# Layer-0 start-up reordered: statistics and normalisation spread over the grouped projection, first gate projection overlapped with emptying the grouped PSUM banks

A Trainium2 kernel in Tile, reviewed for correctness before it was run.

## The reference

~~~python
import math
import jax, jax.numpy as jnp
from jax import lax
import numpy as np
D_MODEL = 2048
BATCH = 1
SEQ = 512
DEPTH = 2
GRID_W = 64
CTX_LEN = 256
D_MIX = D_MODEL
MLA_V = 128
MLA_NOPE = 128
MLA_ROPE = 64
MLA_W = D_MIX // 2
MLA_HEADS = MLA_W // MLA_V
MLA_Q_RANK = 512
MLA_KV_RANK = 256
MLA_SCALE = (MLA_NOPE + MLA_ROPE) ** -0.5
MLA_QB = 128
LRU_W = D_MIX // 4
LRU_BLOCKS = 8
LRU_BW = LRU_W // LRU_BLOCKS
LRU_CONV = 4
LRU_C = 8.0
RET_HEADS = 4
RET_DH = 128
RET_W = RET_HEADS * RET_DH
RET_CHUNK = 128
RET_K_SCALE = RET_DH ** -0.5
ROPE_BASE = 10000.0
LN_EPS = 1e-5
RMS_EPS = 1e-6
ALPHA = (2 * DEPTH) ** 0.25
BETA = (8 * DEPTH) ** -0.25
SPLITS = (MLA_Q_RANK, MLA_KV_RANK, MLA_ROPE, MLA_W,
          LRU_W, LRU_W,
          RET_W, RET_W, RET_W, RET_W)
MIX_IN = sum(SPLITS)
kernel_name = 'hybrid_mla_rglru_retention_dit'
def layer_norm(x, g=None, b=None):
    xf = x.astype(jnp.float32)
    mu = jnp.mean(xf, axis=-1, keepdims=True)
    var = jnp.mean(jnp.square(xf - mu), axis=-1, keepdims=True)
    y = (xf - mu) * lax.rsqrt(var + LN_EPS)
    if g is not None:
        y = y * g.astype(jnp.float32) + b.astype(jnp.float32)
    return y.astype(x.dtype)
def rms_norm(x, g):
    xf = x.astype(jnp.float32)
    y = xf * lax.rsqrt(jnp.mean(jnp.square(xf), axis=-1, keepdims=True) + RMS_EPS)
    return (y * g.astype(jnp.float32)).astype(x.dtype)
def split_cols(u):
    offsets = np.cumsum(SPLITS)[:-1].tolist()
    return jnp.split(u, offsets, axis=-1)
def ada_mod(cond, w, b):
    m = jax.nn.silu(cond) @ w + b
    return jnp.split(m, 3, axis=-1)
def axial_rope_tables(rows, dim, dtype):
    row = jnp.repeat(jnp.arange(rows, dtype=jnp.float32), GRID_W)
    col = jnp.tile(jnp.arange(GRID_W, dtype=jnp.float32), rows)
    quarter = dim // 4
    inv = ROPE_BASE ** (-jnp.arange(quarter, dtype=jnp.float32) / quarter)
    ang = jnp.stack([row[:, None] * inv, col[:, None] * inv], axis=1)
    return jnp.cos(ang).astype(dtype), jnp.sin(ang).astype(dtype)
def apply_rope(x, cos, sin):
    shp = x.shape
    xr = x.reshape(shp[:-1] + (2, 2, shp[-1] // 4))
    if x.ndim == 4:
        cos, sin = cos[:, None], sin[:, None]
    x1, x2 = xr[..., 0, :], xr[..., 1, :]
    out = jnp.stack([x1 * cos - x2 * sin, x2 * cos + x1 * sin], axis=-2)
    return out.reshape(shp)
def mla_queries(q_lat, g, w_uq):
    B, T, _ = q_lat.shape
    q = (rms_norm(q_lat, g) @ w_uq).reshape(B, T, MLA_HEADS, MLA_NOPE + MLA_ROPE)
    return q[..., :MLA_NOPE], q[..., MLA_NOPE:]
def mla_kv(kv_lat, g, w_ukv):
    B, T, _ = kv_lat.shape
    kv = (rms_norm(kv_lat, g) @ w_ukv).reshape(B, T, MLA_HEADS, MLA_NOPE + MLA_V)
    return kv[..., :MLA_NOPE], kv[..., MLA_NOPE:]
def mla_scores(qn, qr, kn, kr):
    return jnp.einsum('bqhd,bkhd->bhqk', qn, kn) + jnp.einsum('bqhd,bkd->bhqk', qr, kr)
def softmax_attend(s, v):
    p = jax.nn.softmax(s.astype(jnp.float32) * MLA_SCALE, axis=-1).astype(v.dtype)
    return jnp.einsum('bhqk,bkhd->bqhd', p, v)
def mla_latent(qn, qr, kn_all, kr_all, v_all):
    B, T = qn.shape[:2]
    nb = T // MLA_QB
    def to_blocks(a):
        return a.reshape((B, nb, MLA_QB) + a.shape[2:]).swapaxes(0, 1)
    def block(args):
        bqn, bqr = args
        return softmax_attend(mla_scores(bqn, bqr, kn_all, kr_all), v_all)
    o = lax.map(block, (to_blocks(qn), to_blocks(qr)))
    return o.swapaxes(0, 1).reshape(B, T, MLA_W)
def mla_mixer(q_lat, kv_lat, k_rope, gate, q_lat_c, kv_lat_c, k_rope_c, gate_c,
              q_norm_g, kv_norm_g, w_uq, w_ukv, cos, sin, need_ctx_out):
    kn_c, v_c = mla_kv(kv_lat_c, kv_norm_g, w_ukv)
    kn, v = mla_kv(kv_lat, kv_norm_g, w_ukv)
    kr = apply_rope(k_rope, cos, sin)
    qn, qr = mla_queries(q_lat, q_norm_g, w_uq)
    qr = apply_rope(qr, cos, sin)
    kn_all = jnp.concatenate([kn_c, kn], axis=1)
    kr_all = jnp.concatenate([k_rope_c, kr], axis=1)
    v_all = jnp.concatenate([v_c, v], axis=1)
    y = mla_latent(qn, qr, kn_all, kr_all, v_all) * jax.nn.silu(gate)
    yc = None
    if need_ctx_out:
        B, L = q_lat_c.shape[:2]
        qn_c, qr_c = mla_queries(q_lat_c, q_norm_g, w_uq)
        o_c = softmax_attend(mla_scores(qn_c, qr_c, kn_c, k_rope_c), v_c)
        yc = o_c.reshape(B, L, MLA_W) * jax.nn.silu(gate_c)
    return y, yc
def short_conv(x, w, b):
    T = x.shape[1]
    left = LRU_CONV // 2
    xp = jnp.pad(x, ((0, 0), (left, LRU_CONV - 1 - left), (0, 0)))
    return sum(xp[:, k:k + T] * w[k] for k in range(LRU_CONV)) + b
def block_diag(x, w, b):
    B, T, _ = x.shape
    y = jnp.einsum('btgi,gij->btgj', x.reshape(B, T, LRU_BLOCKS, LRU_BW), w)
    return y.reshape(B, T, LRU_W) + b
def rglru_coeffs(x, w_r, b_r, w_i, b_i, lam):
    r = jax.nn.sigmoid(block_diag(x, w_r, b_r))
    i = jax.nn.sigmoid(block_diag(x, w_i, b_i))
    log_a = -LRU_C * r * jax.nn.softplus(-lam)
    a = jnp.exp(log_a)
    return a, jnp.sqrt(-jnp.expm1(2.0 * log_a)) * (i * x)
def _lin_combine(e1, e2):
    a1, b1 = e1
    a2, b2 = e2
    return a1 * a2, a2 * b1 + b2
def linear_scan(a, b, h0, reverse):
    if reverse:
        b = b.at[:, -1].add(a[:, -1] * h0)
    else:
        b = b.at[:, 0].add(a[:, 0] * h0)
    _, h = lax.associative_scan(_lin_combine, (a, b), axis=1, reverse=reverse)
    return h
def rglru_mixer(x_lat, gate, x_ctx, gate_c, conv_w, conv_b, w_r, b_r, w_i, b_i, lam, need_ctx_out):
    xl = short_conv(x_lat, conv_w, conv_b)
    xc = short_conv(x_ctx, conv_w, conv_b)
    outs, outs_c = [], []
    for d, reverse in ((0, False), (1, True)):
        a_c, b_c = rglru_coeffs(xc, w_r[d], b_r[d], w_i[d], b_i[d], lam[d])
        h_c = linear_scan(a_c, b_c, jnp.zeros_like(xc[:, 0]), reverse)
        h_c_last = h_c[:, 0] if reverse else h_c[:, -1]
        a, b = rglru_coeffs(xl, w_r[d], b_r[d], w_i[d], b_i[d], lam[d])
        outs.append(linear_scan(a, b, h_c_last, reverse))
        outs_c.append(h_c)
    y = (outs[0] + outs[1]) * jax.nn.silu(gate)
    yc = (outs_c[0] + outs_c[1]) * jax.nn.silu(gate_c) if need_ctx_out else None
    return y, yc
def retention_dir(q, k, v, log_g, r0, include_diag):
    B, T, H, dk = q.shape
    nc = T // RET_CHUNK
    qc = q.reshape(B, nc, RET_CHUNK, H, dk)
    kc = k.reshape(B, nc, RET_CHUNK, H, dk)
    vc = v.reshape(B, nc, RET_CHUNK, H, v.shape[-1])
    idx = jnp.arange(RET_CHUNK, dtype=jnp.float32)
    diff = idx[:, None] - idx[None, :]
    mask = diff >= 0 if include_diag else diff > 0
    decay = jnp.where(mask[None], jnp.exp(jnp.where(mask, diff, 0.0)[None] * log_g[:, None, None]), 0.0)
    decay = decay.astype(q.dtype)
    s = jnp.einsum('bcqhd,bckhd->bchqk', qc, kc) * decay
    inner = jnp.einsum('bchqk,bckhe->bcqhe', s, vc)
    zeta = jnp.exp((RET_CHUNK - 1 - idx)[:, None] * log_g[None]).astype(q.dtype)
    xi = jnp.exp((idx + 1)[:, None] * log_g[None]).astype(q.dtype)
    g_chunk = jnp.exp(RET_CHUNK * log_g).astype(q.dtype)[:, None, None]
    kv_chunk = jnp.einsum('bckhd,kh,bckhe->bchde', kc, zeta, vc)
    def step(r, kv):
        return g_chunk * r + kv, r
    _, r_prev = lax.scan(step, r0, kv_chunk.swapaxes(0, 1))
    cross = jnp.einsum('bcqhd,qh,cbhde->bcqhe', qc, xi, r_prev)
    return (inner + cross).reshape(B, T, H, v.shape[-1])
def retention_ctx_state(k, v, log_g, reverse):
    L = k.shape[1]
    pos = jnp.arange(L, dtype=jnp.float32)
    expo = pos if reverse else (L - 1 - pos)
    w = jnp.exp(expo[:, None] * log_g[None]).astype(k.dtype)
    return jnp.einsum('blhd,lh,blhe->bhde', k, w, v)
def bidir_retention(q, k, v, log_g, r_f, r_b):
    flip = lambda a: jnp.flip(a, axis=1)
    fwd = retention_dir(q, k, v, log_g[0], r_f, True)
    bwd = flip(retention_dir(flip(q), flip(k), flip(v), log_g[1], r_b, False))
    return fwd + bwd
def head_norm(o):
    B, T = o.shape[:2]
    return layer_norm(o).reshape(B, T, RET_W)
def retention_mixer(q, k, v, gate, q_c, k_c, v_c, gate_c, decay_raw, cos, sin, need_ctx_out):
    log_g = jax.nn.log_sigmoid(decay_raw.astype(jnp.float32))
    heads = lambda a: a.reshape(a.shape[0], a.shape[1], RET_HEADS, RET_DH)
    q = apply_rope(heads(q), cos, sin)
    k = apply_rope(heads(k), cos, sin) * RET_K_SCALE
    v = heads(v)
    kc = heads(k_c) * RET_K_SCALE
    vc = heads(v_c)
    r_f = retention_ctx_state(kc, vc, log_g[0], False)
    r_b = retention_ctx_state(kc, vc, log_g[1], True)
    y = head_norm(bidir_retention(q, k, v, log_g, r_f, r_b)) * jax.nn.silu(gate)
    yc = None
    if need_ctx_out:
        zeros = jnp.zeros_like(r_f)
        yc = head_norm(bidir_retention(heads(q_c), kc, vc, log_g, zeros, zeros)) * jax.nn.silu(gate_c)
    return y, yc
def setup_inputs(seed: int = 0) -> dict:
    key = jax.random.key(seed)
    ks = jax.random.split(key, 22)
    f32 = jnp.float32
    nrm = lambda k, shape, s: jax.random.normal(k, shape, f32) * s
    L = DEPTH
    u = jax.random.uniform(ks[17], (L, 2, LRU_W), f32, 0.9, 0.999)
    a0 = u ** (1.0 / LRU_C)
    lru_lambda = jnp.log(a0) - jnp.log1p(-a0)
    gamma0 = 1.0 - 2.0 ** (-5.0 - jnp.arange(RET_HEADS, dtype=f32))
    ret_decay = jnp.log(gamma0) - jnp.log1p(-gamma0) + nrm(ks[18], (L, 2, RET_HEADS), 0.05)
    return {
        'x': nrm(ks[0], (BATCH, SEQ, D_MODEL), 1.0),
        'c': nrm(ks[1], (BATCH, D_MODEL), 1.0),
        'ctx': nrm(ks[2], (BATCH, CTX_LEN, D_MODEL), 1.0),
        'c_ctx': nrm(ks[3], (D_MODEL,), 1.0),
        'w_ada': nrm(ks[4], (L, D_MODEL, 3 * D_MODEL), 0.5 * D_MODEL ** -0.5),
        'b_ada': nrm(ks[5], (L, 3 * D_MODEL), 0.02),
        'w_in': nrm(ks[6], (L, D_MODEL, MIX_IN), D_MODEL ** -0.5),
        'mla_q_norm_g': 1.0 + nrm(ks[7], (L, MLA_Q_RANK), 0.02),
        'mla_kv_norm_g': 1.0 + nrm(ks[8], (L, MLA_KV_RANK), 0.02),
        'mla_w_uq': nrm(ks[9], (L, MLA_Q_RANK, MLA_HEADS * (MLA_NOPE + MLA_ROPE)), MLA_Q_RANK ** -0.5),
        'mla_w_ukv': nrm(ks[10], (L, MLA_KV_RANK, MLA_HEADS * (MLA_NOPE + MLA_V)), MLA_KV_RANK ** -0.5),
        'lru_conv_w': nrm(ks[11], (L, LRU_CONV, LRU_W), LRU_CONV ** -0.5),
        'lru_conv_b': nrm(ks[12], (L, LRU_W), 0.02),
        'lru_w_r': nrm(ks[13], (L, 2, LRU_BLOCKS, LRU_BW, LRU_BW), LRU_BW ** -0.5),
        'lru_b_r': nrm(ks[14], (L, 2, LRU_W), 0.02),
        'lru_w_i': nrm(ks[15], (L, 2, LRU_BLOCKS, LRU_BW, LRU_BW), LRU_BW ** -0.5),
        'lru_b_i': nrm(ks[16], (L, 2, LRU_W), 0.02),
        'lru_lambda': lru_lambda,
        'ret_decay': ret_decay,
        'w_out': nrm(ks[19], (L, D_MIX, D_MODEL), BETA * D_MIX ** -0.5),
        'ln_g': 1.0 + nrm(ks[20], (L, D_MODEL), 0.02),
        'ln_b': nrm(ks[21], (L, D_MODEL), 0.02),
    }
def reference(x, c, ctx, c_ctx, w_ada, b_ada, w_in, mla_q_norm_g, mla_kv_norm_g, mla_w_uq, mla_w_ukv,
              lru_conv_w, lru_conv_b, lru_w_r, lru_b_r, lru_w_i, lru_b_i, lru_lambda, ret_decay,
              w_out, ln_g, ln_b):
    rows = x.shape[1] // GRID_W
    cos_m, sin_m = axial_rope_tables(rows, MLA_ROPE, x.dtype)
    cos_r, sin_r = axial_rope_tables(rows, RET_DH, x.dtype)
    h = layer_norm(x)
    hc = layer_norm(ctx)
    for l in range(DEPTH):
        need_ctx_out = l < DEPTH - 1
        sh, sc, gt = ada_mod(c, w_ada[l], b_ada[l])
        shc, scc, gtc = ada_mod(c_ctx, w_ada[l], b_ada[l])
        u = split_cols((h * (1.0 + sc[:, None]) + sh[:, None]) @ w_in[l])
        uc = split_cols((hc * (1.0 + scc) + shc) @ w_in[l])
        y_mla, yc_mla = mla_mixer(u[0], u[1], u[2], u[3], uc[0], uc[1], uc[2], uc[3],
                                  mla_q_norm_g[l], mla_kv_norm_g[l], mla_w_uq[l], mla_w_ukv[l],
                                  cos_m, sin_m, need_ctx_out)
        y_lru, yc_lru = rglru_mixer(u[4], u[5], uc[4], uc[5], lru_conv_w[l], lru_conv_b[l],
                                    lru_w_r[l], lru_b_r[l], lru_w_i[l], lru_b_i[l], lru_lambda[l],
                                    need_ctx_out)
        y_ret, yc_ret = retention_mixer(u[6], u[7], u[8], u[9], uc[6], uc[7], uc[8], uc[9],
                                        ret_decay[l], cos_r, sin_r, need_ctx_out)
        y = jnp.concatenate([y_mla, y_lru, y_ret], axis=-1) @ w_out[l]
        h_new = layer_norm(ALPHA * h + gt[:, None] * y, ln_g[l], ln_b[l])
        if need_ctx_out:
            yc = jnp.concatenate([yc_mla, yc_lru, yc_ret], axis=-1) @ w_out[l]
            hc = layer_norm(ALPHA * hc + gtc * yc, ln_g[l], ln_b[l])
        h = h_new
    return h
_drawn_inputs = setup_inputs
def setup_inputs(seed=0):
    import zlib
    import numpy as np
    out = dict(_drawn_inputs(seed))
    spreads = {}
    factors = {'ctx': 3.165,
     'b_ada': 3.589,
     'mla_q_norm_g': 8.0,
     'mla_kv_norm_g': 8.0,
     'mla_w_uq': 8.0,
     'mla_w_ukv': 3.19,
     'lru_conv_b': 5.293,
     'lru_w_r': 3.268,
     'lru_b_r': 21.718,
     'lru_b_i': 8.0,
     'ret_decay': 21.992}
    for name, (base, spread) in spreads.items():
        noise = np.random.default_rng([zlib.crc32(name.encode()), seed]).standard_normal(out[name].shape)
        drawn = base * np.exp(spread * noise) if base else spread * noise
        out[name] = __import__('jax').numpy.asarray(drawn.astype(out[name].dtype))
    for name, factor in factors.items():
        out[name] = (out[name] * factor).astype(out[name].dtype)
    return out
~~~

## The kernel before

This version passed the check below.

Parts that the change does not touch are left out, as marked.

~~~python
import math
from contextlib import ExitStack
import numpy as np
import concourse.bacc as bacc
import concourse.bass as bass
import concourse.tile as tile
from concourse import bass_utils, mybir
from concourse._compat import with_exitstack
F32 = mybir.dt.float32
F32R = mybir.dt.float32r
AF = mybir.ActivationFunctionType
OP = mybir.AluOpType
AX = mybir.AxisListType
P = 128
D = 2048
NK = D // P
DEPTH = 2
T_LAT = 512
T_CTX = 256
GRID_W = 64
ALPHA = (2 * DEPTH) ** 0.25
LN_EPS = 1e-5
RMS_EPS = 1e-6
MLA_SCALE = (128 + 64) ** -0.5
RET_SCALE = 128 ** -0.5
ROPE_BASE = 10000.0
TX = 1408
LATE = 8
EARLY = (5, 6)
SPLIT = 7
POOL = (1, 3, 4, 6, 7)
SLACK = [1.9, 0.3, -0.3, -0.5, 2.5]
RING = (15, 15, 15, 15, 13, 10, 8, 8)
KEEP = {"l": 10, "c": 4}
WHOLE = {3: (0, 1), 4: (2,), 5: (3,), 6: (4,), 7: (5, 6)}
RANK = (2, 1, 0, 3)
ROOM = 1.8
URGENT = 1.5
NT = {"l": T_LAT, "c": T_CTX}
OFF = {"l": 0, "c": 512}
YORD = [8, 9, 10, 11, 12, 13, 14, 15, 0, 1, 2, 3, 4, 5, 6, 7]
PAR = {}
# ... lines 43 to 47 left out
NPAR = _n
RET_PERM = np.array([(m // 32) * 64 + b * 32 + m % 32
# ... lines 50 to 71 left out
def hybrid_kernel(ctx: ExitStack, tc: tile.TileContext, a, out_l):
    nc = tc.nc
    ep = ctx.enter_context
    cst = ep(tc.tile_pool(name="cst", bufs=1))
    wst = ep(tc.tile_pool(name="wst", bufs=3))
    whl = ep(tc.tile_pool(name="whl", bufs=5))
    adp = ep(tc.tile_pool(name="adp", bufs=3))
    bigp = ep(tc.tile_pool(name="bigp", bufs=2))
    lp = ep(tc.tile_pool(name="lp", bufs=48))
    cp = ep(tc.tile_pool(name="cp", bufs=50))
    smp = ep(tc.tile_pool(name="smp", bufs=2))
    psA = ep(tc.tile_pool(name="psA", bufs=2, space=bass.MemoryType.PSUM))
    psB = ep(tc.tile_pool(name="psB", bufs=4, space=bass.MemoryType.PSUM))
    dr = ep(tc.tile_pool(name="dr", bufs=1, space=bass.MemoryType.DRAM))
# ... lines 86 to 88 left out
    def LT(dt=F32):
        return lp.tile([P, 512], dt, name=nm("L"), tag="L")
    def CT(dt=F32):
        return cp.tile([P, 256], dt, name=nm("C"), tag="C")
    def ST(s, dt=F32):
        return LT(dt) if s == "l" else CT(dt)
    def BIG():
        return bigp.tile([P, 1552], F32, name=nm("big"), tag="big")
    def SM(w, tag, bufs=2):
        return smp.tile([P, w], F32, name=nm(tag), tag=tag, bufs=bufs)
# ... lines 99 to 129 left out
    V = Engine(nc.vector, 0.07, 0.00104)
    S = Engine(nc.scalar, 0.1, 0.00085)
    G = Engine(nc.gpsimd, 0.15, 0.0021)
# ... lines 133 to 143 left out
    def psum(pool, w, tag):
        t = pool.tile([P, w], F32, name=nm("p" + tag.lower()), tag=tag)
# ... lines 146 to 180 left out
    class Weights:
        def __init__(self, srcs, packed):
            self.srcs, self.packed, self.n, self.st, self.hl, self.depth = srcs, packed, 0, {}, {}, 5
        def load(self, i):
            if i < len(self.srcs) and i not in self.st:
                st = wst.tile([P, 1024], F32, name=nm("ws"), tag="ws")
                fetch(st, self.srcs[i])
                self.st[i] = st
        def high(self, i):
            if i < 2 * len(self.srcs) and i not in self.hl:
                self.load(i // 2)
                hi = whl.tile([P, 512], F32R, name=nm("wh"), tag="wh")
                lo = whl.tile([P, 512], F32R, name=nm("wl"), tag="wl", bufs=4)
# ... lines 194 to 213 left out
        def prepare(self, i):
            for k in range(self.depth):
                self.high(i + k)
                if k < 4:
                    self.low(i + k)
        def get(self):
            i = self.n
            self.n += 1
# ... lines 222 to 228 left out
    def take(n):
        while banks[0] < n:
            yield 0.3
        banks[0] -= n
    def give(n):
        banks[0] += n
    def spawn(g, alone=False, behind=None):
# ... lines 236 to 252 left out
    busy, urgent = [False], [False]
    def step():
        while later and later[0][0] <= clk[0]:
            later.pop(0)[1]()
# ... lines 257 to 277 left out
    def drain():
        while bg:
            clk[0] += 0.5
            step()
    def mm3(pss, wa, wb, xs, first, last, pause=None):
        for ps, (xh, xl) in zip(pss, xs):
            mm(ps, wa, xh, start=first, stop=False)
# ... lines 285 to 289 left out
    ident = cst.tile([P, P], F32, name="ident")
    fetch(ident, a["ident"])
    cvec = cst.tile([P, NK, 2], F32, name="cvec")
    fetch(cvec, a["cc"])
    par = cst.tile([P, DEPTH, NPAR], F32, name="par")
    fetch(par, a["par"])
    ones = cst.tile([P, P], F32, name="ones")
    V.memset(ones, 1.0 / P)
    one32 = cst.tile([P, 32], F32, name="one32")
# ... lines 299 to 301 left out
    cond2 = cst.tile([P, NK, 2], F32, name="cond2")
    act(cond2, cvec, AF.Silu)
    V.tensor_copy(cond[:, :, 0:2], cond2)
    lns = cst.tile([P, 1], F32, name="lns")
    V.memset(lns, math.log(RET_SCALE))
    tiny = cst.tile([P, 1], F32, name="tiny")
    V.memset(tiny, 1e-35)
    ada = [cst.tile([P, 48, 2], F32, name=f"ada{l}") for l in range(DEPTH)]
    GB = [cst.tile([P, 2, 2, NK], F32, name=f"gb{l}") for l in range(DEPTH)]
    spt = cst.tile([P, 16 * DEPTH], F32, name="spt")
# ... lines 312 to 358 left out
    def ada_rest(blocks):
        todo = [(i, k) for i in range(len(blocks)) for k in range(NK)]
        w = {}
        def load(n):
            if n < len(todo):
                i, k = todo[n]
                w[n] = adp.tile([P, 512], F32, name=nm("aw"), tag="aw")
# ... lines 366 to 369 left out
        for i, (l, b) in enumerate(blocks):
            cs = 1 if l == DEPTH - 1 and b >= 8 else 2
            acc = [adp.tile([P, 512], F32, name=nm("acc"), tag=f"acc{c}", bufs=1) for c in range(cs)]
# ... lines 373 to 395 left out
            copyA(acc[0][0:n, 0:256], ps[0:n, 0:256])
            give(1)
            yield acc[0]
            yield from take(1)
# ... lines 400 to 405 left out
            for c in range(cs):
                tt(o[:, :, :, c], ps[:, 0:2 * n].rearrange("p (t c h r) -> p c h t r", t=2, c=cs, h=2)[:, c, :, :, 0],
                   bias, op=OP.add)
            give(1)
            if b == 11:
                gt_block(l, cs)
# ... lines 412 to 420 left out
    def gb_block(l, j, n):
        for i in range(2):
            G = GB[l][:, i, 0, j:j + n]
            B = GB[l][:, i, 1, j:j + n]
# ... lines 425 to 478 left out
    class Stat:
# ... lines 480 to 485 left out
        def add(self, j, z, shifted=False):
            T = self.T
            if j == 0:
                ps = PB()
                mm(ps[:, :T], ones, z, start=True, stop=True)
                copyA(self.s, ps[:, :T])
            if not shifted:
                tt(z, z, self.s, op=OP.subtract)
            if j == 0:
# ... lines 495 to 503 left out
        def finish(self, eps):
# ... lines 505 to 523 left out
            copyA(self.m, pm[:, :self.T])
            give(2)
            yield self.m
        def norm(self, z, pool=True):
            tt(z, z, self.r, op=OP.mult)
            (G if pool else V).tensor_tensor(z, z, self.m, op=OP.subtract)
    def dram(name, n, w, dt=F32):
        return [dr.tile([P, w], dt, name=f"{name}{i}", tag=f"{name}{i}") for i in range(n)]
    res = {s: dram(f"res_{s}", NK, NT[s]) for s in "lc"}
    yd = {(s, k): dram(f"y{k}_{s}", NK, NT[s]) for s in "lc" for k in "hl"}
    gd = {s: dram(f"g_{s}", 8, NT[s]) for s in "lc"}
    def store(o, i, d=2.0):
        defer(max(ready.get(key(i), 0.0) - clk[0], 0.0) + 0.2, lambda: nc.sync.dma_start(o, i))
    def spill_y(i, s, yh, yl):
        store(yd[s, "h"][i], yh.bitcast(F32))
        store(yd[s, "l"][i], yl.bitcast(F32))
    x = {}
    def xget(s, k):
        while (s, k) not in x:
            clk[0] += 0.5
            step()
        return x[s, k]
    def x_high(l, s, j, z):
        i = 0 if s == "l" else 1
        xm, (xh, xl) = ST(s), pair(s)
        if l > 0:
            act(xm, z, AF.Identity, scale=GB[l][:, i, 0, j:j + 1], bias=GB[l][:, i, 1, j:j + 1])
        else:
            ts(xm, z, GB[l][:, i, 0, j:j + 1], GB[l][:, i, 1, j:j + 1], op0=OP.mult, op1=OP.add)
        copyA(xh, xm)
        return xm, xh, xl
    def x_low(s, j, xm, xh, xl):
        tt(xl, xm, xh.bitcast(F32), op=OP.subtract)
        x[s, j] = (xh, xl)
    OUT = [[(m, "lc" if m >= LATE else "l") for m in range(NK)] + [(m, "c") for m in range(LATE)],
           [(m, "l") for m in (*range(NK), *range(NK - SPLIT, NK))]]
    wsrc, packed = [], set()
    for l in range(DEPTH):
        wsrc += [a["wing"][l, j] for j in range(8)]
        tiles = iter(range(len(mtiles(l))))
        for kind, _ in mtiles(l):
            if kind == "mla_kr":
                packed.add(len(wsrc))
                wsrc += [a["wkr"][l]]
            else:
                i = next(tiles)
                wsrc += [a[f"win{l}"][i, b] for b in range(2)]
        wsrc += [a["wmla"][l, i] for i in range(10)]
        wsrc += [a["wout"][l, m, b] for m, _ in OUT[l] for b in range(2)]
    W = Weights(wsrc, packed)
    def project(xs, segs, o=None):
        if o is None:
            ps = PA()
            o = {s: ps[:, OFF[s]:OFF[s] + NT[s]] for s in segs}
        for b in range(4):
            wh, wl = W.get()
            for kk in range(4):
                k = 4 * b + kk
                c = slice(kk * P, (kk + 1) * P)
                mm3([o[s] for s in segs], wh[:, c], wl[:, c], [xs(s, k) for s in segs], k == 0, k == NK - 1, step)
                step()
        return o
    def project_bank(xs):
        for _ in take(1):
            clk[0] += 0.3
            step()
        ps = PB()
        for k in range(NK):
            if k % 4 == 0:
                wh, wl = W.get()
            c = slice(k % 4 * P, k % 4 * P + P)
            mm3([ps], wh[:, c], wl[:, c], [xs("l", k)], k == 0, k == NK - 1)
            step()
        give(1)
        return {"l": ps}
    def project_packed(xs, segs):
        ps = PA()
        o = {s: ps[:, OFF[s]:OFF[s] + NT[s]] for s in segs}
        for k in range(NK):
            if k % 8 == 0:
                w = W.get()
            c = k % 4 * P
            t = w[k // 4 % 2]
            x_ = {s: xs(s, k) for s in segs}
            for n in range(2):
                for s in segs:
                    mm(o[s], t[:, c:c + P], x_[s][n], start=k == 0 and n == 0, stop=k == NK - 1 and n == 1)
            step()
        return o
    def unpack(pss, s):
# ... lines 614 to 618 left out
    SHUF = [(i + 16) % 32 for i in range(32)]
# ... lines 620 to 628 left out
    def rope_tables(k):
        t = [cst.tile([P, 512], F32, name=nm("cs"), tag=f"cs{i}") for i in range(2)]
# ... lines 631 to 637 left out
    PAD = {"l": 0, "c": 516}
    def lru_pad(pss, b, scale=None):
        G.memset(b[:, 0:2], 0.0)
        G.memset(b[:, 514:518], 0.0)
# ... lines 642 to 648 left out
    def lru(l, j, pad, gate, segs):
        st = LT()
        fetch(st, a["gw"][l, j])
        yield pad
        xc = {}
        for s in "lc":
# ... lines 655 to 662 left out
            yield z
        yield st
        w = yield from split_task({"l": st})
        wh, wl = w["l"]
        HALF = [slice(0, 64), slice(64, 128)]
        xz = [{s: ST(s, F32R) for s in "lc"} for _ in range(2)]
# ... lines 669 to 677 left out
        for d in range(2):
# ... lines 679 to 681 left out
            for b in range(2):
                pss[b, "c"] = pc[:, 256 * b:256 * b + 256]
                c = slice((2 * b + d) * P, (2 * b + d + 1) * P)
                for n, w in enumerate((wh, wl)):
                    for s in "lc":
                        mm(pss[b, s], w[:, c], xz[b][s], start=n == 0, stop=n == 1)
            yield pc
            for gi, bias in ((0, "b_r"), (1, "b_i")):
# ... lines 690 to 694 left out
                yield
            give(3)
        aa, hs = {}, {}
        k8 = []
        for d in range(2):
            k8.append(SM(3, "k8"))
            for i, f in enumerate((-8.0, -16.0, 8.0)):
                ts(k8[d][:, i:i + 1], spt[:, 16 * l + 4 * d + j:16 * l + 4 * d + j + 1], f, None, op0=OP.mult)
# ... lines 703 to 742 left out
        for s in segs:
            spill_y(8 + j, s, *y[s])
    def silu_tiles(pss):
        r = {}
        for s, ps in pss.items():
# ... lines 748 to 756 left out
    def ret_decay(l, h):
        t, u = BIG(), BIG()
        fetch(t[:, :TX], a["xtab"])
        yield t
# ... lines 761 to 797 left out
    def ret_head(l, h, q, k, v, gate, segs):
# ... lines 799 to 801 left out
        T = yield from ret_decay(l, h)
# ... lines 803 to 911 left out
    def kr_task(t, cs, kr):
        yield from rope(t["l"], cs)
        kr.update((yield from split_task({"l": t["l"]})))
        kr["c"] = t["c"]
    def small_proj(w, off, xs, segs, pause):
        ps = PA()
        n = len(xs)
# ... lines 919 to 925 left out
    KEYS = [("l", 0), ("l", 1), ("l", 2), ("l", 3), ("c", 0), ("c", 1)]
    class Attention:
        def __init__(self, l, qn, kvn, kr, cs, qsegs, yl):
            self.qn, self.kvn, self.kr, self.cs, self.qsegs = qn, kvn, kr, cs, qsegs
            self.prj = [{} for _ in range(4)]
# ... lines 931 to 943 left out
        def poll(self):
            while True:
# ... lines 946 to 955 left out
                self.after(t, p[3], not p[0])
        def project(self, pr, n):
            o = self.prj[pr]
            if n in (0, 2, 3, 4, 5):
# ... lines 960 to 1063 left out
    class Unit:
# ... lines 1065 to 1094 left out
        def softmax_both(self, ps):
            sm = smp.tile([P, 6], F32, name=nm("softc"), tag="softc", bufs=2)
# ... lines 1097 to 1122 left out
        def softmax(self, ps, qi):
            nkey = len(self.keys) * P
            sc = ps[:, :nkey]
            sm = smp.tile([P, 4], F32, name=nm("soft"), tag="soft", bufs=4)
# ... lines 1127 to 1194 left out
    def out_proj(l, y, stats):
        zs = {s: [] for s in stats}
        held = []
        def xs(s, k):
            if k == 2 and held:
                stats[held[0][0]].add(0, held.pop(0)[1])
            return yget(y[s], YORD[k])
        last = l == DEPTH - 1
        def finish():
# ... lines 1204 to 1209 left out
            for n, stat in enumerate(parts):
                c = (slice(0, T_CTX), slice(T_CTX, T_LAT))[n]
                for m in ms:
# ... lines 1213 to 1222 left out
                    stt(z[m][:, c], ps, ada[l][:, 32 + m, 0:1], z[m][:, c], op0=OP.mult, op1=OP.add)
                    if n == 0 or m < NK - 1:
                        stat.add(m, z[m][:, c], True)
                    if n == 1 and m < NK - 1:
# ... lines 1227 to 1236 left out
        def close(l, z, stat, zg):
# ... lines 1238 to 1241 left out
            free = [v for t in (PA(),) for v in (t[:, 0:512], t[:, 512:1024])] + [PB() for _ in range(3)]
            st = PB()
            units = [(t, q) for q in range(4) for t in range(n)]
            bank = {}
            def fill(u):
                t, q = u
                if not free:
                    p = PA()
                    free.extend((p[:, 0:512], p[:, 512:1024]))
                bank[u] = free.pop(0)
                for j in range(4):
                    i = zg[4 * q + j][:, t * P:(t + 1) * P]
                    pe_note(bank[u], (i,), 0.11)
                    nc.tensor.matmul(bank[u][:, j * P:(j + 1) * P], i, ident, is_transpose=True, start=j == 0,
                                     stop=False, skip_group_check=True)
            def total(q, v, first):
                for t in range(n):
                    mm(st[:, 2 * t + q:2 * t + q + 1], v[:, t * P:(t + 1) * P], one32[:, 0:1],
                       start=first and q == 0 and t == 0, stop=not first, skip_group_check=True)
            total(0, stat.sd, True)
            total(1, stat.qd, True)
# ... lines 1263 to 1270 left out
            v, t_ = SM(n, "st_v"), SM(n, "st_t")
            sv = st[:, 0:2 * n].rearrange("p (t q) -> p t q", q=2)
            ts(mv[:, :, 0], sv[:, :, 0], -1.0 / D, None, op0=OP.mult)
            ts(v, sv[:, :, 1], 1.0 / D, LN_EPS / ALPHA ** 2, op0=OP.mult, op1=OP.add)
# ... lines 1275 to 1278 left out
            hl = smp.tile([P, n, 2, 3], F32R, name=nm("hl"), tag="hl", bufs=1)
# ... lines 1280 to 1282 left out
            rows = p[0:6, 0:n * P]
            free.append(p[:, 512:1024])
            fill(units[5])
            lhs = CT(F32R)[0:6]
# ... lines 1287 to 1289 left out
            for i, u in enumerate(units):
                if u not in bank:
                    fill(u)
                t, q = u
                for c in range(2):
                    mm(bank[u][:, c * 256:c * 256 + 256], lhs[:, t * P:(t + 1) * P], gbr[2 * q + c],
                       start=False, stop=c == 1, skip_group_check=True)
                o = LT()
                if i % 2:
                    act(o, bank[u], AF.Identity, scale=r[:, t:t + 1])
                else:
                    ts(o, bank[u], r[:, t:t + 1], None, op0=OP.mult)
                nc.sync.dma_start(out_l[1].rearrange("(t p c) -> t p c", p=P, c=D)[t][:, q * 512:q * 512 + 512], o)
        gbr = []
        def norm_rows():
            sel = CT()[0:6]
            fetch(sel[:, 0:2], a["sel"])
            for i in range(8):
# ... lines 1308 to 1312 left out
                ts(lo, lo, sel[:, 1:2], None, op0=OP.mult)
                gbr.append(CT(F32R)[0:6])
                stt(gbr[-1], h.bitcast(F32), sel[:, 0:1], lo, op0=OP.mult, op1=OP.add)
                yield 1
        for m, segs in OUT[l]:
# ... lines 1318 to 1322 left out
            for s in segs:
                fetch(z[s], res[s][m])
            ps = project(xs, segs)
            for s in segs:
                i = 0 if s == "l" else 1
                stt(z[s], ps[s], ada[l][:, 32 + m, i:i + 1], z[s], op0=OP.mult, op1=OP.add)
                zs[s].append((m, z[s]))
                if len(zs[s]) == 1:
                    held.append((s, z[s]))
                else:
                    stats[s].add(len(zs[s]) - 1, z[s])
# ... lines 1334 to 1338 left out
                if len(zs[s]) == NK:
                    spawn(norm_task(l, s, [z for _, z in sorted(zs[s], key=lambda t: t[0])], stats[s]), s == "l")
    def norm_task(l, s, zs, stat, c=slice(0, T_LAT)):
        yield from stat.finish(LN_EPS / ALPHA ** 2)
        last = l == DEPTH - 1
        while not last and ("gb", l + 1) not in done:
            yield 0.5
        h = {}
        for m in range(NK + 2):
# ... lines 1348 to 1350 left out
            if 0 < m <= NK:
                z = zs[m - 1]
                yield z
                if not last:
                    h[m - 1] = x_high(l + 1, s, m - 1, z)
                if last or s == "l":
                    o = z if last else ST(s)
                    act(o, z, AF.Identity, bias=pv(l, "ln_b", m - 1), scale=pv(l, "ln_g", m - 1))
                    store(out_l[0].rearrange("(m p t) -> m p t", m=NK, p=P)[m - 1] if last else res[s][m - 1], o, 0 if last else 2)
            if m > 1 and not last:
                yield h[m - 2][1]
                x_low(s, m - 2, *h.pop(m - 2))
                yield
    ep(tc.manual_schedule())
    AD = Ada([(b,) for b in (8, 9, 10, 11, 0, 12, 1, 13, 2, 14, 3, 15, 4, 5, 6, 7)])
    z0 = {"l": [], "c": []}
    def tokens(j2):
        for j in (2 * j2, 2 * j2 + 1):
            for s, src in (("l", a["xT"]), ("c", a["cT"])):
                z = ST(s)
                fetch(z, src[j])
                z0[s].append(z)
    for j in range(1, 8):
        AD.before[4 * j + 4] = lambda j=j: tokens(j)
        AD.then[4 * j + 4] = lambda j=j: (center(j), add_up(j - 1))
    AD.then[36] = lambda: add_up(7)
    spare, turn = [], iter(range(10 ** 9))
    def slot():
        n = next(turn) % 5
        if n == 0:
            return adp.tile([P, 512], F32, name=nm("aw"), tag="aw")
        if n != 2:
            return LT()
        if not spare:
            b = BIG()
            halved.add(b.tensor.name)
            spare.extend(b[:, 512 * i:512 * i + 512] for i in range(3))
# ... lines 1388 to 1393 left out
    shift = {}
    for s in "lc":
        shift[s] = ST(s)
        ps = PB()
        mm(ps[:, :NT[s]], ones, z0[s][0], start=True, stop=True)
        copyA(shift[s], ps[:, :NT[s]])
    sums = PB()
    squares = {s: [ST(s) for _ in range(4)] for s in "lc"}
    def center(j2):
        for j in (2 * j2, 2 * j2 + 1):
            for s in "lc":
                z = z0[s][j]
                tt(z, z, shift[s], op=OP.subtract)
                act(squares[s][j % 4], z, AF.Square)
    def add_up(j2):
        for j in (2 * j2, 2 * j2 + 1):
            for i, s in enumerate("lc"):
                for n, v in enumerate((z0[s][j], squares[s][j % 4])):
                    g = 64 * i + 32 * n
                    mm(sums[g:g + 32, :NT[s]], one32, v, start=j == 0, stop=j == NK - 1, tile_position=(0, g),
                       skip_group_check=True)
    rstd, rmean = {}, {}
    def statistics():
        sd = LT()
        V.memset(sd[64:128, 256:512], 0.0)
        copyA(sd[0:64], sums[0:64])
        copyA(sd[64:128, 0:256], sums[64:128, 0:256])
        yield
        yield
        yield
        ps = PB()
        for t in range(4):
            transpose(ps[:, t * P:(t + 1) * P], sd[:, t * P:(t + 1) * P])
        tot = CT()[:, 0:16].rearrange("p (t q) -> p t q", q=4)
        V.tensor_reduce(tot, ps.rearrange("p (t q r) -> p t q r", q=4, r=32), axis=AX.X, op=OP.add)
        mu, v, t = SM(6, "st_mu6", 1), SM(6, "st_v6", 1), SM(6, "st_t6", 1)
        for i, c in enumerate((slice(0, 4), slice(4, 6))):
            n = c.stop - c.start
            ts(mu[:, c], tot[:, 0:n, 2 * i], 1.0 / (D * 32), None, op0=OP.mult)
            ts(v[:, c], tot[:, 0:n, 2 * i + 1], 1.0 / (D * 32), LN_EPS, op0=OP.mult, op1=OP.add)
        tt(t, mu, mu, op=OP.mult)
        tt(v, v, t, op=OP.subtract)
        yield
        r = yield from rsq(v, 6)
        tt(mu, mu, r, op=OP.mult)
        yield
        for dst, col in ((rstd, r), (rmean, mu)):
            dst["l"] = LT()
            bc = spread(col[:, 0:4], 4)
            yield
            yield
            copyA(dst["l"], bc)
            yield
            yield
        bc = PB()
        for t in range(4):
            transpose(bc[:, t * P:(t + 1) * P], (r, mu)[t // 2][:, 4 + t % 2:5 + t % 2].to_broadcast([P, P]))
        yield
        for n, dst in enumerate((rstd, rmean)):
            dst["c"] = CT()
            copyA(dst["c"], bc[:, 256 * n:256 * n + 256])
        yield
    def group_psum():
        pl_, pc_ = [PA(), PA()], [PB(), PB()]
        return [{"l": pl_[j // 2][:, (j % 2) * 512:(j % 2) * 512 + 512],
                 "c": pc_[j // 2][:, (j % 2) * 256:(j % 2) * 256 + 256]} for j in range(4)]
    xt, kept = {}, []
    def scaled(j2):
        g_block(2 * j2, 2)
        ks = [(s, k) for k in (2 * j2, 2 * j2 + 1) for s in "lc"]
        for s, k in ks:
            xt[s, k] = pair(s)
            act(xt[s, k][0], z0[s][k], AF.Identity, scale=GB[0][:, "lc".index(s), 0, k:k + 1])
        for s, k in ks:
            stt(xt[s, k][1], z0[s][k], GB[0][:, "lc".index(s), 0, k:k + 1], xt[s, k][0].bitcast(F32),
                op0=OP.mult, op1=OP.subtract)
    def whole(j2):
        b_block(2 * j2, 2)
        ks = [(s, k) for k in (2 * j2, 2 * j2 + 1) for s in "lc"]
        for s, k in ks:
            z = z0[s][k]
            tt(z, z, rstd[s], op=OP.mult)
            tt(z, z, rmean[s], op=OP.subtract)
            yield
        h = []
        for s, k in ks:
            i = "lc".index(s)
            xm, (xh, xl) = ST(s), pair(s)
            act(xm, z0[s][k], AF.Identity, scale=GB[0][:, i, 0, k:k + 1], bias=GB[0][:, i, 1, k:k + 1])
            copyA(xh, xm)
            h.append((xm, xh, xl))
            yield
        for (s, k), v in zip(ks, h):
            x_low(s, k, *v)
            if k < KEEP[s]:
                kept.append((s, k))
            yield
    def group(xps, j2, segs, xs=xget, pause=lambda: None):
        for k in (2 * j2, 2 * j2 + 1):
            wh, wl = W.get()
            for j in range(4):
                c = slice(j * P, (j + 1) * P)
                v = {s: xs(s, k) for s in segs}
                for s in segs:
                    st_ = k == 0 and (s == "l" or j % 2 == 0)
                    mm(xps[j][s], wh[:, c], v[s][0], start=st_, stop=False, skip_group_check=True)
                    mm(xps[j][s], wh[:, c], v[s][1], start=False, stop=False, skip_group_check=True)
                pause()
                for s in segs:
                    mm(xps[j][s], wl[:, c], v[s][0], start=False, stop=k == NK - 1, skip_group_check=True)
                pause()
                step()
    def chain(*gs):
        for g in gs:
            yield from g
    def calls(*fs):
        for f in fs:
            f()
            yield
    def drained(g):
        for _ in g:
            pass
    center(0)
    for n in range(2):
        W.high(n)
        W.low(n)
    for _ in AD.steps(slot, 15):
        pass
    scaled(0)
    xps = group_psum()
    carry = iter(())
    for i in range(8):
        W.depth = (2, 3)[i] if i < 2 else 5
        st = [AD.steps(slot, RING[i]) for _ in range(1 if i == 7 else 2)]
        if i == 0:
            st[0] = chain(st[0], calls(lambda: scaled(1)))
        work = chain(carry, *st)
        also = statistics() if i == 2 else iter(())
        out = kept[:]
        del kept[:]
        if 0 < i < 7:
            scaled(i + 1)
        vec = chain(calls(*[lambda g=carry: drained(g)]), *[whole(j) for j in WHOLE.get(i, ())])
        def pause():
            next(work, None)
            next(also, None)
            if out:
                s, k = out.pop(0)
                nc.sync.dma_start(res[s][k], z0[s][k])
            for _ in range(1 + (i in (3, 7))):
                next(vec, None)
        group(xps, i, "lc", lambda s, k: xt[s, k], pause)
        for _ in chain(work, also) if i == 7 else chain(carry, st[0], also, vec):
            pass
        carry = st[-1]
    bank = {s: PB()[:, :NT[s]] for s in "lc"}
    banks[0] -= 2
    def fix_pads(pads):
        cols = LT()
        cv = cols.rearrange("p (k c) -> p k c", c=32)
        V.memset(cols, 0.0)
        for n in range(2):
            V.tensor_copy(cv[:, :, 2 * n:2 * n + 2], GB[0][:, :, n, :].rearrange("p i k -> p k i"))
        w = {}
        def load(k):
            w[k] = LT()
            fetch(w[k], a["wing"][0, k // 2, :, k % 2 * 512:k % 2 * 512 + 512])
        for k in range(4):
            load(k)
        yield cols
        yield from take(1)
        ps = PB()
        for q in range(4):
            yield [w[4 * q + g] for g in range(4)]
            for g in range(4):
                k = 4 * q + g
                mm(ps[32 * g:32 * g + 32, :], cv[:, k, :], w.pop(k), start=q == 0, stop=q == 3, tile_position=(0, 32 * g))
            if q < 3:
                for g in range(4):
                    load(4 * q + 4 + g)
        yield ps
        ev = LT()
        copyA(ev, ps)
        yield ev
        pt = PB()
        for j in range(4):
            transpose(pt[:, j * P:(j + 1) * P], ev[:, j * P:(j + 1) * P])
        give(1)
        yield pt
        o = CT()[:, 0:16].rearrange("p (j r) -> p j r", j=4)
        V.tensor_reduce(o, pt.rearrange("p (j g r) -> p j r g", j=4, g=4)[:, :, 0:4, :], axis=AX.X, op=OP.add)
        ts(o[:, :, 0:2], o[:, :, 0:2], -1.0, None, op0=OP.mult)
        yield o
        for j in range(4):
            for i, s in enumerate("lc"):
                z = pads[j][:, PAD[s] + 2:PAD[s] + 2 + NT[s]]
                stt(z, rmean[s], o[:, j, i:i + 1], z, op0=OP.mult, op1=OP.add)
                act(z, z, AF.Identity, bias=o[:, j, 2 + i:3 + i])
            yield pads[j]
    pads0 = []
    for j in range(4):
        if j % 2 == 0:
            b = BIG()
        if j == 2:
            for _ in chain(vec, whole(7)):
                pass
        pads0.append(b[:, 776 * (j % 2):776 * (j % 2) + 776])
        lru_pad(xps[j], pads0[j], rstd)
    for k in range(NK):
        for s in "lc":
            if k >= KEEP[s]:
                store(res[s][k], z0[s][k], 0)
    spawn(fix_pads(pads0), True)
    spawn(softplus_neg(), True)
    lanes.append([ada_rest([(0, 8 + b) for b in range(4)] + [(1, b) for b in range(12)]), 0.0])
    for l in range(DEPTH):
        last = l == DEPTH - 1
        qsegs = "l" if last else "lc"
        def proj(segs, o=None):
            return project(xget, segs, o)
        def mla_gates(js, products=lambda: proj(qsegs)):
            for j in js:
                g = silu_tiles(products())
                for s in qsegs:
                    store(gd[s][j], g[s])
        pads = []
        if l == 0:
            pads = pads0
        gates = []
        for j in range(4):
            gates.append({})
            if l == 0:
                spawn(lru(l, j, pads[j], gates[j], qsegs), True)
        if l == 0:
            for j in range(4):
                gates[j].update(silu_tiles(proj(qsegs, None if j else bank)))
                if j == 0:
                    give(2)
        else:
            pa = [PA(), PA()]
            gps = [{"l": pa[j // 2][:, (j % 2) * 512:(j % 2) * 512 + 512]} for j in range(4)]
            for j2 in range(8):
                group(gps, j2, "l")
            for j in range(4):
                gates[j].update(silu_tiles(gps[j]))
            mla_gates([0], lambda: project_bank(xget))
            for j in range(4):
                if j % 2 == 0:
                    b = BIG()
                pads.append(b[:, 776 * (j % 2):776 * (j % 2) + 776])
                lru_pad(proj("lc"), pads[-1])
                spawn(lru(l, j, pads[j], gates[j], qsegs), True)
        mla_gates(range(l, EARLY[l]))
        cs = rope_tables(0)
        for h in range(4):
            q = ret_qk_evac(proj(qsegs))
            spawn(ret_rope(q, cs))
            k = ret_qk_evac(proj("lc"))
            spawn(ret_rope(k, cs))
            v = {}
            spawn(ret_vt(raw_tiles(proj("lc")), v))
            g = silu_tiles(proj(qsegs))
            spawn(ret_head(l, h, q, k, v, g, qsegs))
        cs2 = rope_tables(1)
        kv = [raw_tiles(proj("lc")) for _ in range(2)]
        kvn = [{}, {}]
        spawn(rms(l, "kvg", kv, kvn))
        pss = project_packed(xget, "lc")
        t = {"l": unpack(pss, "l"), "c": psplit(unpack(pss, "c"), "c")}
        kr = {}
        spawn(kr_task(t, cs2, kr))
        ql = [raw_tiles(proj(qsegs)) for _ in range(4)]
        qn = [{} for _ in range(4)]
        spawn(rms(l, "qg", ql, qn))
        mla_gates(range(EARLY[l], 8))
        drain()
        flush()
        y = {s: {} for s in qsegs}
        def reload():
            for i in YORD[:3]:
                y_load("l", i, y["l"])
                yield 1
        at = Attention(l, qn, kvn, kr, cs2, qsegs, y["l"])
        loaded = False
        busy[0] = True
        while at.iS[0] < len(at.units) or at.a < 2:
            if not at.go(True):
                step()
            if not loaded and not at.steps and at.iV > 3 * len(at.units) // 4:
                loaded = True
                spawn(reload())
        while ("gt", l) not in done:
            if not at.go(True):
                step()
        busy[0] = False
        drain()
        agenda.append(at)
        def rest():
            while agenda:
                yield 0.3
            flush()
            if not last:
                for i in YORD:
                    y_load("c", i, y["c"])
                    yield 1
        spawn(rest())
        for i in YORD[3:14]:
            y_load("l", i, y["l"])
        b0, b1 = BIG(), BIG()
        stats = {"l": Stat(T_LAT, [b0[:, 0:512], b0[:, 512:1024], b0[:, 1024:1536], b1[:, 0:512]])}
        if not last:
            stats["c"] = Stat(T_CTX, [b1[:, 512 + 256 * i:768 + 256 * i] for i in range(4)])
            x.clear()
        urgent[0] = ("gb", l + 1) not in done and not last
        out_proj(l, y, stats)
    drain()
    flush()
def rope_table(dim):
# ... lines 1712 to 1715 left out
    col = np.tile(np.arange(GRID_W, dtype=np.float32), rows)
# ... lines 1717 to 1721 left out
def host_arrays(x, c, ctx, c_ctx, w_ada, b_ada, w_in, mla_q_norm_g, mla_kv_norm_g, mla_w_uq, mla_w_ukv,
                lru_conv_w, lru_conv_b, lru_w_r, lru_b_r, lru_w_i, lru_b_i, lru_lambda, ret_decay,
                w_out, ln_g, ln_b):
    L = DEPTH
    cont = np.ascontiguousarray
    def vec(v):
        v = np.asarray(v)
        return v.reshape(L, -1, P).transpose(2, 0, 1)
    A = {}
# ... lines 1731 to 1733 left out
    dec = np.broadcast_to(np.asarray(ret_decay).reshape(L, 8)[None], (P, L, 8))
    parts = {"b_ada": vec(b_ada), "conv_w": vec(lru_conv_w), "conv_b": vec(lru_conv_b), "b_r": vec(lru_b_r),
             "b_i": np.roll(vec(lru_b_i), 64, 0), "lam": vec(lru_lambda), "dec": dec, "qg": vec(mla_q_norm_g),
             "kvg": vec(mla_kv_norm_g), "ln_g": vec(ln_g), "ln_b": vec(ln_b)}
    A["par"] = cont(np.concatenate([parts[k] for k in PAR], axis=2))
    w_ada = np.asarray(w_ada)
# ... lines 1740 to 1773 left out
def build(arrays):
    nc = bacc.Bacc("TRN2", target_bir_lowering=False, num_devices=1)
    a = {k: nc.dram_tensor(k, v.shape, mybir.dt.from_np(v.dtype), kind="ExternalInput").ap() for k, v in arrays.items()}
    o = nc.dram_tensor("out", (2, D * T_CTX), F32, kind="ExternalOutput").ap()
# ... lines 1778 to 1781 left out
def kernel(**inputs):
    arrays = host_arrays(**inputs)
    nc = build(arrays)
    res = bass_utils.run_bass_kernel_spmd(nc, [arrays], core_ids=[0])
    o = np.asarray(res.results[0]["out"])
    return np.ascontiguousarray(np.concatenate([o[0].reshape(D, T_CTX).T, o[1].reshape(T_CTX, D)]))[None]
~~~

## The change

The change aims to keep TensorE busy while the first layer's inputs are normalised. Statistics and the `whole(j)` normalisation no longer have to finish inside one group iteration: their generators carry over into later groups, after a few pauses left free. The first gate projection runs in the two spare PSUM banks, and its pauses advance the remaining normalisation and the copies of the grouped result into the LRU pads. Residual tiles not yet written out by then are stored afterwards.

~~~diff
--- before.py
+++ after.py
@@ -570,18 +570,18 @@
                 wsrc += [a[f"win{l}"][i, b] for b in range(2)]
         wsrc += [a["wmla"][l, i] for i in range(10)]
         wsrc += [a["wout"][l, m, b] for m, _ in OUT[l] for b in range(2)]
     W = Weights(wsrc, packed)
-    def project(xs, segs, o=None):
+    def project(xs, segs, o=None, pause=None):
         if o is None:
             ps = PA()
             o = {s: ps[:, OFF[s]:OFF[s] + NT[s]] for s in segs}
         for b in range(4):
             wh, wl = W.get()
             for kk in range(4):
                 k = 4 * b + kk
                 c = slice(kk * P, (kk + 1) * P)
-                mm3([o[s] for s in segs], wh[:, c], wl[:, c], [xs(s, k) for s in segs], k == 0, k == NK - 1, step)
+                mm3([o[s] for s in segs], wh[:, c], wl[:, c], [xs(s, k) for s in segs], k == 0, k == NK - 1, pause or step)
                 step()
         return o
     def project_bank(xs):
         for _ in take(1):
@@ -1417,11 +1417,10 @@
         sd = LT()
         V.memset(sd[64:128, 256:512], 0.0)
         copyA(sd[0:64], sums[0:64])
         copyA(sd[64:128, 0:256], sums[64:128, 0:256])
-        yield
-        yield
-        yield
+        for _ in range(8):
+            yield
         ps = PB()
         for t in range(4):
             transpose(ps[:, t * P:(t + 1) * P], sd[:, t * P:(t + 1) * P])
         tot = CT()[:, 0:16].rearrange("p (t q) -> p t q", q=4)
@@ -1520,31 +1519,34 @@
     for _ in AD.steps(slot, 15):
         pass
     scaled(0)
     xps = group_psum()
-    carry = iter(())
+    carry, also, vec = iter(()), iter(()), iter(())
     for i in range(8):
         W.depth = (2, 3)[i] if i < 2 else 5
         st = [AD.steps(slot, RING[i]) for _ in range(1 if i == 7 else 2)]
         if i == 0:
             st[0] = chain(st[0], calls(lambda: scaled(1)))
         work = chain(carry, *st)
-        also = statistics() if i == 2 else iter(())
+        if i == 2:
+            also = statistics()
         out = kept[:]
         del kept[:]
         if 0 < i < 7:
             scaled(i + 1)
-        vec = chain(calls(*[lambda g=carry: drained(g)]), *[whole(j) for j in WHOLE.get(i, ())])
+        vec = chain(vec, calls(lambda g=carry: drained(g)), *[whole(j) for j in WHOLE.get(i, ())])
+        late = iter(range(3))
         def pause():
             next(work, None)
-            next(also, None)
+            if next(also, 0) is None or next(late, None) is not None:
+                return
             if out:
                 s, k = out.pop(0)
                 nc.sync.dma_start(res[s][k], z0[s][k])
             for _ in range(1 + (i in (3, 7))):
                 next(vec, None)
         group(xps, i, "lc", lambda s, k: xt[s, k], pause)
-        for _ in chain(work, also) if i == 7 else chain(carry, st[0], also, vec):
+        for _ in work if i == 7 else chain(carry, st[0]):
             pass
         carry = st[-1]
     bank = {s: PB()[:, :NT[s]] for s in "lc"}
     banks[0] -= 2
@@ -1590,16 +1592,25 @@
                 stt(z, rmean[s], o[:, j, i:i + 1], z, op0=OP.mult, op1=OP.add)
                 act(z, z, AF.Identity, bias=o[:, j, 2 + i:3 + i])
             yield pads[j]
     pads0 = []
-    for j in range(4):
-        if j % 2 == 0:
-            b = BIG()
-        if j == 2:
-            for _ in chain(vec, whole(7)):
-                pass
-        pads0.append(b[:, 776 * (j % 2):776 * (j % 2) + 776])
-        lru_pad(xps[j], pads0[j], rstd)
+    def empty(n):
+        b = BIG()
+        for j in (0, 1):
+            pads0.append(b[:, 776 * j:776 * j + 776])
+            lru_pad(xps[n + j], pads0[-1], rstd)
+            yield
+    rest = chain(vec, empty(0), whole(7), empty(2))
+    def more():
+        for _ in range(3):
+            next(rest, None)
+        step()
+    first_gate = silu_tiles(project(xget, "lc", bank, more))
+    give(2)
+    for _ in rest:
+        pass
+    for s, k in kept:
+        store(res[s][k], z0[s][k], 0)
     for k in range(NK):
         for s in "lc":
             if k >= KEEP[s]:
                 store(res[s][k], z0[s][k], 0)
@@ -1608,10 +1619,10 @@
     lanes.append([ada_rest([(0, 8 + b) for b in range(4)] + [(1, b) for b in range(12)]), 0.0])
     for l in range(DEPTH):
         last = l == DEPTH - 1
         qsegs = "l" if last else "lc"
-        def proj(segs, o=None):
-            return project(xget, segs, o)
+        def proj(segs):
+            return project(xget, segs)
         def mla_gates(js, products=lambda: proj(qsegs)):
             for j in js:
                 g = silu_tiles(products())
                 for s in qsegs:
@@ -1624,12 +1635,11 @@
             gates.append({})
             if l == 0:
                 spawn(lru(l, j, pads[j], gates[j], qsegs), True)
         if l == 0:
-            for j in range(4):
-                gates[j].update(silu_tiles(proj(qsegs, None if j else bank)))
-                if j == 0:
-                    give(2)
+            gates[0].update(first_gate)
+            for j in range(1, 4):
+                gates[j].update(silu_tiles(proj(qsegs)))
         else:
             pa = [PA(), PA()]
             gps = [{"l": pa[j // 2][:, (j % 2) * 512:(j % 2) * 512 + 512]} for j in range(4)]
             for j2 in range(8):
~~~

## The check

The check is the build for the chip, then a run in the instruction-level simulator with its race detector on. The run must end, and the outputs must be finite and agree with the reference within bounds. The ways it can end:

A. it passes
B. a data race: two accesses to the same memory (SBUF, PSUM or DRAM) that nothing orders, a PSUM bank conflict among them
C. a semaphore race: a wait that different increments can meet, or an increment or clear that is not ordered with a wait and can change what the wait sees
D. deadlock or hang: instructions wait on each other for ever, whether the build finds the cycle, the simulator stops, or the run times out
E. NaN or inf turns up in an output or on the way
F. wrong values: finite, but they differ from the reference by more than the check allows
G. a read of memory that was never written or still holds another tile's data, or an access out of bounds
H. the build refuses the kernel: no space, an operand or instruction that the hardware rules do not allow, or a check of the builder such as low-precision accumulation
I. the chip stops the program with an error

## The review, before the run

**Availability of `x` (build-time endless loop).** `xget` spins on `step()`, and `step()` never advances `rest`; only `more()` does. So every `x[s, k]` must exist when the first gate asks for it.
- A group has 16 pauses, of which `late` removes 3. Groups 4, 5 and 6 give 13 pulls each and group 7 gives 26, so at least 65 in all, even if group 3 gives none.
- Each `whole` yields 12 times and the `drained` calls add one each. Cumulative needs are 65 for `whole(4)`, 78 for `whole(5)`, 90 for `whole(6)`, 92 with `empty(0)`, and 104 for `whole(7)`.
- With one `more()` per k, worth 3 pulls, there are 95 pulls at k=10, 101 at k=12 and 107 at k=14. Each covers its need, the last by only 3 in this worst case.

**Statistics before normalisation.** `statistics()` has 20 yields plus those of `rsq`. It takes all of group 2 and some of group 3. `if next(also, 0) is None ...: return` holds `vec` back until it ends. If `rsq` yields tiles instead of None, those pauses fall in group 2, where `vec` holds only `drained` calls. `rstd` and `rmean` therefore exist before `whole(0)`.

**Shift blocks.** `vec` keeps its order, so each `drained(carry)` still precedes its `whole`. `whole(7)` follows `for _ in work`. Draining a finished generator again does nothing. `next(work, None)` still runs first in every pause, so `sums` should be complete when copied in group 2.

**PSUM.** While the first gate runs, `group_psum` holds both `PA` tiles and two `PB` tiles, and `bank` takes the other two `PB`. That is exactly 8 banks. `whole` and `lru_pad` show no new `PB`; `b_block` is not shown but has no evident need of one. `give(2)` follows the evacuation.

**`L` slots (48).** Normalising later also means releasing `z0` later.
- Groups 4 to 7 stay near 41 to 46, counting `z0`, `x`, `xt`, the `xm` temporaries, the ada ring and `rstd`/`rmean`.
- In `whole(7)` there are 32 `x`, at most 10 unsaved `z0`, 2 statistics tiles and 2 `xm`, so 46.
- At the first gate's evacuation there are 44 plus one or two.

**`C` slots (50).** 32 `x`, 12 `z0`, 2 statistics tiles and 2 `xm` make 48.

**Least trusted place: the start of `fix_pads`.** Up to 10 `z0`, 32 `x`, 2 statistics tiles and the gate make 45. Its first segment takes `cols` plus four weight tiles, which would reach 50. It fits only if the deferred `store` calls are issued first. They fall due about 0.2 after the clock at that point. The next projection issues several matmuls before its first `step()`, and `step()` empties `later` before other work. That should leave about 35 plus 5. Whether `mm` advances `clk` by enough lies in code not shown.

**Later lanes.** LRU tasks now start one projection later relative to TensorE order, so gates, pads in `BIG` and retention tiles could overlap more. Layer 1 already runs `lru` with all four gates alive and 32 `x` tiles. That suggests the budget holds.

**Residual stores.** `out` holds only a handful of items against 13 pops, so none is lost when it is replaced. What stays in `kept` is stored by the new loop, and `k >= KEEP[s]` by the old one. Each tile is stored once, after `x_low`.

**Names and closures.** `rest` is redefined as a function only after `more` was last used. `proj` loses its `o` argument, and no remaining caller in view passes one.

**Races and numerics.** Tile orders the conflicting accesses that it tracks, and the emission change adds no untracked sharing. The arithmetic is the same per tile, the weight order from `W.get()` is unchanged, and `pads0` still holds four views in order.

Chances: A 0.76, B 0.02, C 0.01, D 0.11, E 0.01, F 0.03, G 0.02, H 0.03, I 0.01.

Forecast: A

## The result

The version passed the check. It also gave the right result on a Trainium2 chip.

## An earlier try

An earlier version of this change produced NaN or inf:

~~~text
NonfiniteError: res_l8_119 has 65536 nan elements, 100%
~~~

From that version to this one:

~~~diff
--- before.py
+++ after.py
@@ -1602,18 +1602,20 @@
     rest = chain(vec, empty(0), whole(7), empty(2))
     def more():
         for _ in range(3):
             next(rest, None)
         step()
     first_gate = silu_tiles(project(xget, "lc", bank, more))
     give(2)
     for _ in rest:
         pass
+    for s, k in kept:
+        store(res[s][k], z0[s][k], 0)
     for k in range(NK):
         for s in "lc":
             if k >= KEEP[s]:
                 store(res[s][k], z0[s][k], 0)
     spawn(fix_pads(pads0), True)
     spawn(softplus_neg(), True)
     lanes.append([ada_rest([(0, 8 + b) for b in range(4)] + [(1, b) for b in range(12)]), 0.0])
     for l in range(DEPTH):
         last = l == DEPTH - 1
~~~

## Why

**The residual stores (settled by the earlier try).** `whole(j)` records each finished tile below `KEEP[s]` with `kept.append((s, k))`. A group takes that list at its top with `out = kept[:]` and `del kept[:]`, and its pauses store it. The last taking is at the top of group 7. `KEEP = {"l": 10, "c": 4}` fitted the old schedule: `whole(4)`, which makes k = 8 and 9, was driven to its end inside group 6, so group 7 stored those tiles.

The change lets `vec` run over into later groups. The counts are these.
- A group has 2 × 4 × 2 = 16 pauses, and `late` keeps three of them from `vec`.
- `statistics()` has 20 yields besides those of `rsq`. It takes all of group 2 and at least four pauses of group 3, which leaves at most 9 × 2 = 18 pulls there.
- Groups 4 to 6 give 13 pulls each, so at most 57 pulls exist before group 7. Taking one more in group 2 would make 58.
- The order in `vec` from group 2 on is two `drained` calls, `whole(0)`, `whole(1)`, then one call and one `whole` for each of groups 4 to 6. `whole(4)` fills pulls 54 to 65.
- It appends ("l", 8) at pull 62 and ("l", 9) at pull 64.

Both appends come after group 7 has emptied `kept`. In the earlier try nothing read the list again, and the other loop stores only `k >= KEEP[s]`. So `res["l"][8]` was not written before layer 0's `fetch(z[s], res[s][m])`, which had no write to wait for. The error names `res_l8` with 65536 NaN elements, which is 128 × 512, one whole latent tile.

This version adds `for s, k in kept: store(res[s][k], z0[s][k], 0)` after `for _ in rest: pass`. By then every `whole` has ended. A tile is stored from `out`, from what is left in `kept`, or by the `KEEP` loop, and each exactly once.

**Statistics before use.** `if next(also, 0) is None or next(late, None) is not None: return` holds `vec` back on every pause in which `statistics()` yields None. `whole(0)` reads `rstd` and `rmean`, and no longer relies on a drain at the end of group 2. Without this return, `whole(0)` could be reached before those entries exist (not run).

**Inputs of the first gate.** `xget` waits by calling `step()`, which does not advance `rest`. At least 65 pulls precede the projection, and `more()` adds three per call. With one call per k, there are 95 at k = 10, 101 at k = 12 and 107 at k = 14. `whole(5)`, `whole(6)` and `whole(7)` end at 78, 90 and 104. Fewer pulls in `more()` could leave `xget` looping in the build (not run). The build ended, so every tile was there.

**PSUM.** `group_psum()` holds two `PA` and two `PB` tiles, and `bank` holds the other two `PB`. `lru_pad` empties the group's banks while the gate accumulates in its own. `give(2)` follows `silu_tiles`.

**In-place data.** `scaled(i + 1)` reads `z0` at the top of group i (`scaled(1)` within group 0), and `whole` overwrites it. Delaying `whole` keeps that order. `empty(0)` and `empty(2)` fill `pads0` in the order 0 to 3.

**What is not settled.** The passing run shows that the slots of tags "L" and "C" suffice, but not by what margin. The yields of `rsq` and the rest of the body of `mm3` are among the lines left out. Neither changes the bound of 58 pulls against 62.

## On a chip

The result reports the right output on a Trainium2 chip, so the values of this version were seen there too. What the dropped store of the earlier try would have given on a chip is open: the simulator fills unwritten memory with NaN, and nothing shown says what such DRAM holds on hardware.

## The review in hindsight

The forecast was right. The step that counts is "What stays in `kept` is stored by the new loop, and `k >= KEEP[s]` by the old one", with the check that `out` is never replaced while it still holds items. The earlier try shows that this closed the one place known to have failed.

The review did not say that the new loop is essential. Its own count put the end of `whole(4)` at 65 pulls; set against at most 58 before group 7, it would have named latent tiles 8 and 9.

The `xget` paragraph rightly said that a wait on `step()` cannot advance `rest`. The slot total "Groups 4 to 7 stay near 41 to 46" was stated without the sum behind it; the run bears out only that the tiles fit.

## What to carry to other kernels

When work that was finished inside a loop trip may run over into later trips, look for every list that a trip hands to the next one, and ask who empties it after the last trip. Count the pulls available against the pulls needed: here a constant such as `KEEP` matched the old schedule, and two tiles slipped past the last hand-over. A scheduler that orders accesses cannot supply a write that the code never issues.
